# A change to a kernel

A Trainium2 kernel in raw Bass. Each change is traced through the code before it is run; then its result is given, and at the end why.

## The inputs

From the reference program:

~~~python
D_MODEL = 1024
BATCH = 1
SEQ = 512
DEPTH = 1
CTX_LEN = 256
GRID_W = 64
EXPAND = 2
D_INNER = EXPAND * D_MODEL
D_FOURIER = D_INNER // 4
FOURIER_GROUP = 64
N_FOURIER_GROUPS = D_FOURIER // FOURIER_GROUP
D_SSD = D_INNER - D_FOURIER
SSD_HEAD_DIM = 64
N_SSD_HEADS = D_SSD // SSD_HEAD_DIM
N_BC_GROUPS = 4
HEADS_PER_GROUP = N_SSD_HEADS // N_BC_GROUPS
D_STATE = 128
CONV_K = 3
CONV_CH = D_SSD + 2 * N_BC_GROUPS * D_STATE
CHUNK = 128
D_PROJ = 2 * D_FOURIER + D_SSD + CONV_CH + 2 * N_SSD_HEADS
PROJ_SPLITS = (D_FOURIER, 2 * D_FOURIER, 2 * D_FOURIER + D_SSD, 2 * D_FOURIER + D_SSD + CONV_CH)
EPS = 1e-6
DEPTH_2 = 2
HEAD_DIM = 64
HG_HEADS = 4
HG_WIDTH = HG_HEADS * HEAD_DIM
HG_CHUNK = 64
ATT_HEADS = 8
ATT_KV_HEADS = 2
ATT_WIDTH = ATT_HEADS * HEAD_DIM
ATT_KV_WIDTH = ATT_KV_HEADS * HEAD_DIM
WINDOW = 128
ROPE_THETA = 10000.0
SG_GROUPS = 4
SG_WIDTH = SG_GROUPS * HEAD_DIM
SG_CHUNK = 128
MIX_WIDTH = HG_WIDTH + ATT_WIDTH + SG_WIDTH
D_FF = 2816
N_NORMS = 8
def setup_inputs(seed=0):
    out = dict(first_inputs(seed))
    for name, value in second_inputs(seed + 1).items():
        if name != "x":
            out[name + "_2"] = value
    return out
def setup_inputs(seed=0):
    import zlib
    import numpy as np
    out = dict(_drawn_inputs(seed))
    spreads = {}
    factors = {'ctx': 8.0,
     'c_ctx': 8.0,
     'conv_b': 4.689,
     'd_skip': 4.04,
     'ssd_norm_w': 2.971,
     'b_fourier': 24.215,
     'attn_sinks_2': 8.0,
     'sg_ln_gain_2': 3.16,
     'hgrn_norm_gain_2': 3.584}
    for name, (base, spread) in spreads.items():
        noise = np.random.default_rng([zlib.crc32(name.encode()), seed]).standard_normal(out[name].shape)
        drawn = base * np.exp(spread * noise) if base else spread * noise
        out[name] = __import__('jax').numpy.asarray(drawn.astype(out[name].dtype))
    for name, factor in factors.items():
        out[name] = (out[name] * factor).astype(out[name].dtype)
    return out
~~~

## The kernel

This version passes the check below. Parts that the changes do not touch are left out, as marked.

~~~python
from contextlib import ExitStack
import numpy as np
import concourse.bass as bass
from concourse import mybir
F32 = mybir.dt.float32
F32R = mybir.dt.float32r
I32 = mybir.dt.int32
U8 = mybir.dt.uint8
ALU = mybir.AluOpType
ACT = mybir.ActivationFunctionType
AX = mybir.AxisListType
P = 128
SEQ = 512
CTX = 256
D = 1024
# ... lines 16 to 18 left out
UNIT = 8
# ... lines 20 to 28 left out
D_FOUR = 512
D_SSD = 1536
HEADS = 24
GROUPS = 4
GRID_W = 64
ROWS = SEQ // GRID_W
FT4 = D_FOUR // P
# ... lines 36 to 47 left out
    first, tile, block, tiles = {}, {}, 0, 0
    for name, n, k in stages:
        first[name], tile[name] = block, tiles
# ... lines 51 to 56 left out
        self.nc, self.ctx, self.counted = nc, ctx, counted
        self.sems, self.n, self.values, self.freed = {}, {}, {}, {}
# ... lines 59 to 63 left out
    def done(self, name, *keys, bank_of=None):
        s = self.sem(name)
        self.n[name] += 1
        for key in keys:
            assert (name, key) not in self.values, (name, key)
            self.values[name, key] = self.n[name]
        if bank_of is not None:
            self.freed[bank_of] = (name, self.n[name])
        return s, 1
    def after(self, name, key):
        if self.counted is None:
            return self.sem(name), 1
        return self.sem(name), self.counted[0][name, key]
# ... lines 77 to 82 left out
C_ID, C_ONE, C_BLK, C_ROT, C_TRI, C_NEGF, C_NEGB = range(0, 7 * P, P)
# ... lines 84 to 86 left out
C_COLS = C_SEL + 1
def fixed_tables():
    p, f = np.arange(P)[:, None], np.arange(P)[None, :]
    table = np.zeros((P, C_COLS), np.float32)
# ... lines 91 to 107 left out
    part = 2 * np.pi * np.outer(c, c) / 64
# ... lines 109 to 123 left out
def build(nc, a, out, counted, stages, blocks=(1, 2)):
    first_block, first_tile, units = stream_plan(stages)
    ctx = ExitStack()
    with ctx:
        ev = Events(nc, ctx, counted)
        done, after, bank_free = ev.done, ev.after, ev.bank_free
        base = -(-nc.sbuf_base // 32) * 32
        def at(name, offset, shape, dt=F32):
            return nc.alloc_sbuf_tensor_at(name, [P, *shape], dt, offset=base + offset)
        def loads(*names):
            return {n: ctx.enter_context(nc.semaphore(f"loaded_{n}")) for n in names}
        KB = 1024
# ... lines 136 to 142 left out
        CONST = 96 * KB
        DYN = CONST + 15 * KB
        table = at("table", CONST, [C_COLS])
# ... lines 146 to 152 left out
        inv_rms = at("inv_rms", CONST + 11 * KB, [SEQ])
        sq_sum = at("sq_sum", CONST + 13 * KB, [SEQ])
        tmp = [at(f"tmp{i}", DYN + 88 * KB + 2 * KB * i, [SEQ]) for i in range(3)]
# ... lines 156 to 161 left out
        MX = DYN + 39 * KB
# ... lines 163 to 166 left out
        k_dec = at("k_dec", MX + 16 * KB, [2, SEQ])
        hg_att = at("hg_att", MX + 20 * KB, [4, SEQ])
        k_tok = at("k_tok", MX + 28 * KB, [2, 4, P])
        v_tok = at("v_tok", MX + 32 * KB, [2, 4, P])
        state = at("state", MX + 36 * KB, [3, 2, P])
        tot = at("tot", MX + 48 * KB, [2, 4])
# ... lines 173 to 182 stand in the diff
        sg_o = at("sg_o", MX + 10 * KB, [2, SEQ])
        ln_sq = at("ln_sq", MX + 14 * KB, [2, SEQ])
        ctx_raw = at("ctx_raw", DYN + 56 * KB, [KT, CTX])
        ctx_hi = at("ctx_hi", DYN + 40 * KB, [KT, CTX], F32R)
# ... lines 187 to 202 left out
        cum = at("cum", CONST + 7 * KB, [SEQ + CTX])
        dft_c = at("dft_c", CONST + 10 * KB, [2 * P])
        u_in = at("u_in", 80 * KB, [FT4, SEQ])
        h0 = [at("h0_f", 88 * KB, [D_SSD]), at("h0_b", DYN + 64 * KB, [D_SSD])]
        dft_t = at("dft_t", 48 * KB, [2, 4, SEQ])
# ... lines 208 to 213 stand in the diff
        decay = [d[:, 0:4 * SEQ].rearrange("p (i t) -> p i t", t=SEQ) for d in decay_all]
        decay_d = [d[:, :].rearrange("p (i t) -> p i t", t=SEQ + P)[:, :, 0:P] for d in decay_all]
        c_dec = [at(f"c_dec{i}", DYN + (76 - 4 * i) * KB, [2, SEQ]) for i in range(2)]
# ... lines 217 to 230 left out
        ident = table[:, C_ID:C_ID + P]
# ... lines 232 to 234 left out
        banks = ctx.enter_context(nc.psum_tensor("banks", [P, 8, SEQ], F32))
        bank = [banks[:, i] for i in range(8)]
        acc = bank[:4]
        norm_bank = bank[4]
        mix_bank = bank[5:]
        turn_bank = [norm_bank, mix_bank[2]]
# ... lines 241 to 273 left out
        def _(act):
# ... lines 275 to 284 left out
            def tile_ready(stage, m, k):
                last = (first_block[stage] + (m + 1) * k - 1) // UNIT
                high_parts(last + SLOTS)
                act.wait_ge(*after("product", (stage, m)))
            def squares(name, q, k, src, bank_of=None):
# ... lines 290 to 292 left out
                act.activation(dst, src, ACT.Square).then_inc(*done(name, (q, k), bank_of=bank_of))
            def norm_in(q, gain):
                for k in range(KT):
                    act.wait_ge(*after("h_new", (q, k)))
# ... lines 297 to 313 stand in the diff
                act.wait_ge(*after("z", (layer, 3)))
                act.activation(gate_b[:, :, :], z[:, 2:4], ACT.Sigmoid)
                act.activation(key_k[:, :, :], z[:, 2:4], ACT.Sigmoid, scale=-1.0).then_inc(*done("hg_sig", layer))
# ... lines 317 to 324 left out
                act.activation(q_dec[:, :, :], q_dec[:, :, :], ACT.Ln).then_inc(*done("hg_ln", layer))
# ... lines 326 to 334 left out
                act.activation(gate_b[:, :, :], gate_b[:, :, :], ACT.Exp).then_inc(*done("hg_exp", (layer, "end")))
                for g in range(2):
                    act.wait_ge(*after("hg_kt", (layer, g)))
                    act.activation(k_tok[:, g], bank[4 + g][:].rearrange("p (n f) -> p n f", f=P), ACT.Copy)\
                        .then_inc(*done("hg_ktok", (layer, g)))
                for g in range(2):
                    act.wait_ge(*after("hg_o", (layer, g)))
# ... lines 342 to 348 stand in the diff
            def attention(layer):
                act.wait_ge(*after("att_vt", layer))
                act.activation(va_tok[:, :, :], mix_bank[2][:].rearrange("p (n f) -> p n f", f=P), ACT.Copy)\
# ... lines 352 to 358 stand in the diff
                                       accum_out=st[:, 3, e:e + 1])
                    act.activation(st[:, 4], st[:, 2], ACT.Exp).then_inc(*done("att_exp", (layer, i)))
                def turned(i):
                    k0 = 1 if i % 4 == 0 else 0
                    act.wait_ge(*after("att_turned", (layer, i)))
                    act.activation(probs_t[i % 2][:, :, k0:], turn_bank[i % 2][:].rearrange(
                        "p (e k f) -> p e k f", e=2, f=P)[:, :, k0:], ACT.Copy).then_inc(*done("att_pt", (layer, i)))
# ... lines 366 to 375 left out
            def gating(layer):
                act.wait_ge(*after("z", (layer, IN_T - 1)))
# ... lines 378 to 384 stand in the diff
                                   ACT.Copy).then_inc(*done("sg_tok", (layer, g)))
# ... lines 386 to 388 left out
            def first_block_act():
                act.dma_start(h[:, :, :], a["x"].rearrange("p (k t) -> p k t", t=SEQ)).then_inc(ld["h"], 16)
                act.dma_start(par1[:, :], a["par1"]).then_inc(ld["par1"], 16)
                act.dma_start(ctx_raw[:, :, :], a["ctx"].rearrange("p (k t) -> p k t", t=CTX)).then_inc(ld["ctx"], 16)
# ... lines 393 to 397 left out
                act.activation(c_hi[:, :, :], c_silu[:, :, :], ACT.Copy).then_inc(*done("c_high", 0))
                high_parts(SLOTS)
                act.wait_ge(ld["h"], 16)
                act.activation(x_sq[:, :, :], h[:, :, :], ACT.Square).then_inc(*done("x_sq", "x"))
# ... lines 402 to 409 stand in the diff
                    act.wait_ge(*after("in_scaled", (k, 0)))
                    act.activation(xhi[:, k], x_scaled[:, k], ACT.Identity, bias=mod[:, k, 0:1])\
# ... lines 412 to 415 left out
                for m in range(IN1A_T):
                    tile_ready("in1a", m, KT)
                    t = first_tile["in1a"] + m
                    if m == DT0:
                        act.activation(dt_raw[:, 0:SEQ], acc[t % 4][:], ACT.Identity, bias=par1[:, P1_DTB:P1_DTB + 1])\
                            .then_inc(*done("dt_raw", 0, bank_of=t))
                        act.activation(dt_raw[:, SEQ:], ctx_bank[0][:, 0:CTX], ACT.Identity,
                                       bias=par1[:, P1_DTB:P1_DTB + 1]).then_inc(*done("dt_raw", 1))
# ... lines 424 to 447 left out
                for i in range(4):
                    act.wait_ge(*after("four_tok", i))
                    b = 4 + 2 * (i % 2)
                    act.activation(four_tok[:, i].rearrange("p (a j) c f -> p a (j c f)", a=2), banks[:, b:b + 2, :], ACT.Copy)\
                        .then_inc(*done("four_tok_out", i))
                for j in range(FT4):
                    act.wait_ge(*after("four", 3))
# ... lines 455 to 472 stand in the diff
                act.dma_start(h[:, :, :], a["x"].rearrange("p (k t) -> p k t", t=SEQ)).then_inc(ld["x_again"], 16)
                act.dma_start(tmp[0][:].bitcast(I32), a["positions"].broadcast_to([P, SEQ])).then_inc(ld["pos"], 16)
                turn_angles()
                for m in range(KT):
# ... lines 477 to 483 stand in the diff
                act.wait_ge(*after("conv", m))
                if m >= C0:
                    act.activation(c_x[:, n], buf[:, 0:SEQ], ACT.Silu, bias=b).then_inc(*done("conv_out", m))
                elif m < XS0:
                    act.activation(b_x[:, n], buf[:, 0:SEQ], ACT.Silu, bias=b)
                    act.activation(buf[:, SEQ:], buf[:, SEQ:], ACT.Silu, bias=b).then_inc(*done("conv_out", m))
                else:
                    act.activation(buf[:, :], buf[:, :], ACT.Silu, bias=b).then_inc(*done("conv_out", m))
# ... lines 492 to 517 left out
            def head(hd):
                rf, rb = bank[2 * (hd % 2)], bank[2 * (hd % 2) + 1]
                e, dg = decay[hd % 2], diag[hd % 2]
                act.wait_ge(*after("ssd_diag", hd))
                if hd >= 2:
                    act.wait_ge(*after("ssd_y", hd - 2))
                for i in range(4):
                    bf, bb = bias_tok[:, i, hd:hd + 1], bias_tok[:, i, HEADS + hd:HEADS + hd + 1]
                    if i < 3:
                        act.activation(e[:, i, (i + 1) * P:], rf[:, (i + 1) * P:], ACT.Exp, bias=bf)
                    if i:
                        act.activation(e[:, i, 0:i * P], rb[:, 0:i * P], ACT.Exp, bias=bb)
# ... lines 530 to 537 stand in the diff
                    act.activation(tmp[t][:], zs[:, 3 * g + t], ACT.Square).then_inc(*done("ssd_sq", (g, t)))
            eps = small[:, 0:1]
            act.dma_start(table[:, :], a["table"]).then_inc(ld["table"], 16)
            act.dma_start(masks_f[:, :, :], a["masks"].rearrange("p (l f) -> p l f", f=P)).then_inc(ld["masks"], 16)
            act.dma_start(par2[:, :, :], a["par2"].rearrange("l p c -> p l c")).then_inc(ld["par2"], 16)
            if 1 not in blocks:
                act.dma_start(tmp[0][:].bitcast(I32), a["positions"].broadcast_to([P, SEQ])).then_inc(ld["pos"], 16)
                act.dma_start(h[:, :, :], a["x"].rearrange("p (k t) -> p k t", t=SEQ)).then_inc(ld["h"], 16)
            act.wait_ge(*after("prepared", "logits"))
            act.activation(small[:, 8:12], small[:, 8:12], ACT.Exp).then_inc(*done("prepared_act", "logits"))
# ... lines 548 to 555 left out
                high_parts(SLOTS)
            for layer in range(DEPTH):
# ... lines 558 to 564 stand in the diff
                            tile_ready(gu, 2 * j + 1, KT)
                            act.wait_ge(*after("gate_scaled", (q, j)))
                            act.activation(tmp[0][:], tmp[0][:], ACT.Silu).then_inc(*done("silu", (q, j)))
                            act.wait_ge(*after("act_formed", (q, j)))
                            act.activation(act_hi[:, j], tmp[1][:], ACT.Copy).then_inc(*done("act_high", (q, j)))
# ... lines 570 to 578 left out
                    else:
# ... lines 580 to 584 left out
                        for m in range(KT):
                            tile_ready(("gate", layer), m, KT)
                            act.wait_ge(*after("gate2_scaled", (layer, m)))
                            act.activation(y_dyn[:, m], tmp[m % 2][:], ACT.Sigmoid)\
                                .then_inc(*done("gate2", (layer, m)))
                        for m in range(KT):
# ... lines 591 to 603 stand in the diff
                    if k > 1:
                        v.wait_ge(*after("sq_added", (name, q, k - 1)))
                    v.tensor_tensor(sq_sum[:], sq_sum[:], tmp[1 + k % 2][:], ALU.add)\
                        .then_inc(*done("sq_added", (name, q, k)))
# ... lines 608 to 614 stand in the diff
                    if k < KT and q_post == "first":
                        v.scalar_tensor_tensor(h[:, k], h[:, k], gain_post[:, k:k + 1], inv_rms[:],
                                               ALU.mult, ALU.mult).then_inc(*done("h_new", (q_pre, k)))
                    elif k < KT and q_post is not None:
                        if k:
                            v.wait_ge(*after("h_new", (q_pre, k - 1)))
# ... lines 621 to 623 left out
                        v.tensor_tensor(h[:, k], h[:, k], tmp[0][:], ALU.add)\
                            .then_inc(*done("h_new", (q_pre, k)))
                    if k and q_pre != "last":
                        v.wait_ge(*after("x_high", (q_pre, k - 1)))
                        v.scalar_tensor_tensor(xlo[:, k - 1], h[:, k - 1], gain_pre[:, k - 1:k],
# ... lines 629 to 636 stand in the diff
                    .then_inc(*done("mix_low", (layer, t)))
            def hgrn(layer):
                v.memset(hg_att[:, :, :], 0.0)
                v.memset(k_dec[:, :, :], 0.0)
# ... lines 641 to 705 left out
                for g in range(2):
                    v.wait_ge(*after("hg_kv", (layer, g)))
                    for n in range(3):
                        for e in range(2):
# ... lines 710 to 713 left out
                            else:
                                v.wait_ge(*after("hg_state", (layer, g, n - 1, e)))
                                v.scalar_tensor_tensor(state[s, n, g, s], state[s, n - 1, g, s],
# ... lines 717 to 723 stand in the diff
                        .then_inc(*done("hg_normed", (layer, g)))
# ... lines 725 to 729 left out
            def attention(layer):
                for i in range(5):
# ... lines 732 to 735 left out
                    v.tensor_tensor(tmp[0][:], zi, cos_t[:], ALU.mult)
                    v.tensor_tensor(tmp[1][:], acc[i % 4][:], sin_t[:], ALU.mult)\
                        .then_inc(*done("att_rot_terms", (layer, i)))
                    v.wait_ge(*after("att_rot_terms", (layer, i)))
# ... lines 740 to 750 stand in the diff
                    v.wait_ge(*after("att_masked", (layer, i)))
                    v.tensor_reduce(st[:, 0], sc[:, :, w0:], AX.X, ALU.max).then_inc(*done("att_max", (layer, i)))
                    v.wait_ge(*after("att_max", (layer, i)))
                    v.tensor_tensor(st[:, 0], st[:, 0], sink, ALU.max).then_inc(*done("att_max2", (layer, i)))
                    v.wait_ge(*after("att_max2", (layer, i)))
                    v.tensor_scalar(st[:, 1], st[:, 0], -1.0, None, ALU.mult)
# ... lines 757 to 763 stand in the diff
                    v.reciprocal(st[:, 6], st[:, 5]).then_inc(*done("att_rden", (layer, i)))
                    v.wait_ge(*after("att_rden", (layer, i)))
                    v.tensor_tensor(sc[:, :, w0:], sc[:, :, w0:], st[:, 6].unsqueeze(2).broadcast_to([P, 2, 2 * P - w0]),
# ... lines 767 to 774 left out
            def gating(layer):
                v.wait_ge(ld[f"mix{layer}"], 16)
                tri = table[:, C_TRI:C_TRI + P].unsqueeze(1).broadcast_to([P, 4, P])
                v.tensor_tensor(sg_w[:, :, :], mixpar[:, M2_SGW:M2_COLS].rearrange("p (g t) -> p g t", t=P), tri,
                                ALU.mult).then_inc(*done("sg_w", layer))
# ... lines 780 to 786 stand in the diff
                                           ALU.mult, ALU.mult).then_inc(*done("ln_out", (layer, g)))
                for g in range(2):
                    v.wait_ge(*after("sg_mixed", (layer, g)))
                    bias = mixpar[:, M2_SGB + g * P:M2_SGB + (g + 1) * P].unsqueeze(1).broadcast_to([P, 4, P])
# ... lines 791 to 798 left out
            def prepare():
                ready = lambda key: v.wait_ge(*after("prepared", key))
# ... lines 801 to 830 left out
            def prepare_angles():
# ... lines 832 to 843 left out
                for name, dst, turn in (("cos", cos_t, 0.25), ("sin", sin_t, 0.0)):
# ... lines 845 to 851 left out
                    src = tmp[2]
                    for n, c in enumerate((c1, c2, c3)):
# ... lines 854 to 856 left out
                        src = dst
# ... lines 858 to 862 left out
            def first_block_dve():
# ... lines 864 to 871 stand in the diff
                    .then_inc(*done("mod", 0))
                v.wait_ge(*after("mod", 0))
                v.scalar_tensor_tensor(in_scale[:, :, :], mod[:, KT:2 * KT], 1.0,
                                       par1[:, P1_NORM:P1_NORM + KT].unsqueeze(2).broadcast_to([P, KT, 2]),
                                       ALU.add, ALU.mult).then_inc(*done("in_scale", 0))
                v.wait_ge(*after("in_scale", 0))
                v.wait_ge(*after("inverse", "ctx"))
                def lows(k):
                    for c, (src, hi, lo) in enumerate(((x_scaled, xhi, xlo), (ctx_scaled, ctx_hi, ctx_lo))):
                        v.wait_ge(*after("in_high", (k, c)))
                        v.scalar_tensor_tensor(lo[:, k], src[:, k], mod[:, k, c:c + 1], hi[:, k].bitcast(F32),
                                               ALU.add, ALU.subtract).then_inc(*done("in_low", (k, c)))
# ... lines 884 to 894 left out
                for d in range(2):
                    if d:
                        v.wait_ge(*after("state", (0, GROUPS - 1)))
# ... lines 898 to 903 left out
                for j in range(FT4):
                    v.wait_ge(*after("four_high", j))
                    v.tensor_tensor(four_lo[:, j], bank[4 + j], four_hi[:, j].bitcast(F32), ALU.subtract)\
                        .then_inc(*done("four_low", j))
                for m in range(FT4):
                    t = first_tile["four"] + m
# ... lines 910 to 924 stand in the diff
                    v.wait_ge(*after("mix1_high", t))
                    v.tensor_tensor(mix1_lo(t), mix1(t), mix1_hi(t).bitcast(F32), ALU.subtract)\
# ... lines 927 to 938 left out
            def convolve(m):
# ... lines 940 to 945 left out
                src = acc[t % 4][:].rearrange("p (y x) -> p y x", x=GRID_W)
                dst = buf[:, 0:SEQ].rearrange("p (y x) -> p y x", x=GRID_W)
                v.tensor_scalar(dst, src, w[:, 4:5], None, ALU.mult).then_inc(*done("conv_tap", (m, 4)))
                last = 4
# ... lines 950 to 1005 left out
            def masked_diagonals(hd):
                v.wait_ge(*after("ssd_rows", hd))
                for d, neg in enumerate((C_NEGF, C_NEGB)):
                    ins = v.tensor_tensor(diag[hd % 2][:, d], bank[2 * (hd % 2) + d].rearrange("p (i f) -> p i f", f=P),
                                          table[:, neg:neg + P].unsqueeze(1).broadcast_to([P, 4, P]), ALU.add)
                ins.then_inc(*done("ssd_diag", hd))
            def head(hd):
                e, ed, dg = decay[hd % 2], decay_d[hd % 2], diag[hd % 2]
                v.wait_ge(*after("ssd_exp", hd))
                v.tensor_tensor(ed, ed, dg[:, 1], ALU.add).then_inc(*done("ssd_sum", hd))
                v.wait_ge(*after("ssd_sum", hd))
                if hd % 6 == 0:
                    v.wait_ge(*after("cbt", (hd // 6, 3)))
                v.tensor_tensor(e[:, :, :], e[:, :, :], cbt[:, :, :], ALU.mult).then_inc(*done("ssd_cb", hd))
                v.wait_ge(*after("ssd_cb", hd))
                v.scalar_tensor_tensor(ed, ident.unsqueeze(1).broadcast_to([P, 4, P]), par1[:, P1_D + hd:P1_D + hd + 1],
                                       ed, ALU.mult, ALU.add).then_inc(*done("ssd_m", hd))
                v.wait_ge(*after("ssd_row_exp", hd))
                cd = c_dec[hd % 2][:, :, :]
                v.tensor_tensor(cd, cd, c_x[:, hd // 6].unsqueeze(1).broadcast_to([P, 2, SEQ]), ALU.mult)\
                    .then_inc(*done("ssd_c", hd))
            def gate_tile(t):
# ... lines 1028 to 1034 stand in the diff
                                           ALU.mult, ALU.mult).then_inc(*done("mix1", FT4 + t))
            prepare()
# ... lines 1037 to 1111 left out
        def _(pe):
# ... lines 1113 to 1148 left out
            def hgrn(layer):
# ... lines 1150 to 1179 left out
                for g in range(2):
                    pe.wait_ge(*after("hg_state", (layer, g, 2, 1)))
                    for n in range(4):
# ... lines 1183 to 1186 left out
                        for e in range(2):
                            s = slice(64 * e, 64 * e + 64)
                            mm = pe.matmul(acc[2 + g][s, cs], v_tok[:, g, n, s], hg_att[:, 2 * g + e, cs],
# ... lines 1190 to 1193 left out
            def attention(layer):
# ... lines 1195 to 1200 left out
                def score(i):
                    t, n = divmod(i, 4)
                    if i == 0:
                        pe.wait_ge(*after("att_roped", (layer, 4)))
                    if i >= 2:
                        pe.wait_ge(*after("att_masked", (layer, i - 2)))
                    w0 = P if n == 0 else 0
                    for e in range(2):
                        s = slice(64 * e, 64 * e + 64)
                        mm = pe.matmul(acc[2 * (i % 2) + e][:, w0:2 * P], z[s, 8 + t, n * P:(n + 1) * P],
                                       z[s, 12, (n - 1) * P + w0:(n + 1) * P], start=True, stop=True)
                    mm.then_inc(*done("att_scores", (layer, i)))
                def turn_probs(i):
                    pe.wait_ge(*after("att_probs", (layer, i)))
                    if i >= 2:
                        pe.wait_ge(*after("att_pt", (layer, i - 2)))
# ... lines 1217 to 1223 stand in the diff
                    pe.wait_ge(*after("att_pt", (layer, i)))
                    if n == 0 and t >= 2:
                        pe.wait_ge(*after("mix_low", (layer, 2 + t - 2)))
                    k0 = 1 if n == 0 else 0
                    for e in range(2):
                        s = slice(64 * e, 64 * e + 64)
                        for k in range(k0, 2):
                            mm = pe.matmul(mix_bank[t % 2][s, n * P:(n + 1) * P], va_tok[:, n - 1 + k, s],
# ... lines 1232 to 1244 stand in the diff
                for g in range(2):
                    mm = pe.matmul(mix_bank[0][:], ones, z[:, 16 + g], start=(g == 0), stop=(g == 1))
                mm.then_inc(*done("ln_mean", layer))
                sum_features((layer, "ln"), after("ln_sq", layer), mix_bank[1][:], [ln_sq[:, 0], ln_sq[:, 1]])
# ... lines 1249 to 1253 left out
                for g in range(2):
                    for n in range(4):
                        for e in range(2):
                            s, f = slice(64 * e, 64 * e + 64), (2 * g + e) * 64
                            mm = pe.matmul(mix_bank[2 * g][s, n * P:(n + 1) * P], sg_tok[:, n, f:f + 64], sg_w[:, 2 * g + e],
                                           start=True, stop=True)
                    mm.then_inc(*done("sg_mixed", (layer, g)))
            def first_block_pe():
# ... lines 1262 to 1264 left out
                for m in range(ADA_T):
# ... lines 1266 to 1268 left out
                    for k in range(KT):
# ... lines 1270 to 1272 left out
                        mm = pe.matmul(dst, w_l, c_hi[:, k], start=False, stop=(k == KT - 1))
# ... lines 1274 to 1286 left out
            def in_tile(stage, m, with_ctx):
                t, u = first_tile[stage] + m, first_block[stage] // UNIT + m
                dst, cdst = acc[t % 4][:], ctx_bank[m % 2][:, 0:CTX]
                if counted and t - 4 >= ADA_T:
                    pe.wait_ge(*bank_free(t - 4))
# ... lines 1292 to 1298 stand in the diff
                        pe.wait_ge(*after("in_low", (k, 1)))
                    w_h, w_l = whi[:, u % SLOTS, k], wlo[:, u % SLOTS, k]
                    first, last = k == 0, k == KT - 1
                    pe.matmul(dst, w_h, xhi[:, k], start=first, stop=False)
# ... lines 1303 to 1307 left out
                    mm = pe.matmul(dst, w_l, xhi[:, k], start=False, stop=last)
                mm.then_inc(*done("product", ("unit", u), (stage, m)))
            def turn_conv(m):
# ... lines 1311 to 1316 left out
                for i in range(2):
                    mm = pe.transpose(mix_bank[2][:, i * P:(i + 1) * P], buf[:, SEQ + i * P:SEQ + (i + 1) * P], ident)
                mm.then_inc(*done("conv_turned", m))
            def states():
# ... lines 1321 to 1323 left out
                for i in range(2):
                    mm = pe.transpose(bank[5][:, i * P:(i + 1) * P], dt[1][:, SEQ + i * P:SEQ + (i + 1) * P], ident)
                mm.then_inc(*done("dt_turned", 0))
                for d in range(2):
                    pe.wait_ge(*after("ctx_weighted", d))
                    for g in range(GROUPS):
                        if d:
                            pe.wait_ge(*after("h0", (0, g)))
                        for i in range(2):
                            mm = pe.matmul(bank[4 + g][:, 0:384], ctx_b_tok[:, i, g * P:(g + 1) * P],
                                           ctx_weighted[:, i, g * 384:(g + 1) * 384], start=(i == 0), stop=(i == 1))
                        mm.then_inc(*done("state", (d, g)))
            def fourier():
                pe.wait_ge(ld["dft_c"], 16)
                pe.wait_ge(*after("h0", (1, GROUPS - 1)))
                for i in range(4):
                    if i >= 2:
                        pe.wait_ge(*after("four_tok_out", i - 2))
                    for j in range(FT4):
                        mm = pe.matmul(bank[4 + 2 * (i % 2) + j // 2][:, (j % 2) * 2 * P:(j % 2 + 1) * 2 * P],
                                       u_in[:, j, i * P:(i + 1) * P], dft_c[:, :], start=True, stop=True)
                    mm.then_inc(*done("four_tok", i))
                pe.wait_ge(*after("four_tok_out", 3))
                pe.wait_ge(ld["dft_t"], 16)
                for j in range(FT4):
                    for n in range(8):
                        c, i = n % 2, n // 2
                        mm = pe.matmul(bank[4 + j], four_tok[:, i, j, c], dft_t[:, c, i], start=(n == 0), stop=(n == 7))
                    mm.then_inc(*done("four", j))
            def ssd():
                def rows(hd):
# ... lines 1355 to 1365 stand in the diff
                        if i >= 2:
                            pe.wait_ge(*after("cbt", (g, i - 2)))
                        elif i == 0 and g:
                            pe.wait_ge(*after("ssd_cb", 6 * g - 1))
                        pe.matmul(bank[6 + i % 2], b_x[:, g, i * P:(i + 1) * P], c_x[:, g], start=True, stop=True)\
                            .then_inc(*done("cb", (g, i)))
                def y(hd):
# ... lines 1373 to 1380 left out
                    for d in range(2):
                        mm = pe.matmul(dst, h0[d][:, s], c_dec[hd % 2][:, d], start=False, stop=(d == 1))
                    mm.then_inc(*done("ssd_y", hd))
# ... lines 1384 to 1394 stand in the diff
                    if hd % 6 == 5 and hd + 1 < HEADS:
                        cb((hd + 1) // 6)
                group_sum(GROUPS - 1)
            pe.wait_ge(ld["table"], 16)
# ... lines 1399 to 1419 left out
def blocks_of(w, rows=None):
# ... lines 1421 to 1505 left out
~~~

## The check

Each version is built for the chip and then run in the instruction-level simulator with its race detector on. The run must end, and the outputs must be finite and agree with the reference within bounds. A version can fail by a data race, a semaphore race, a deadlock, NaN or inf, wrong values, a read of memory that it has not written, or a refusal by the build. The simulator fills memory that was never written with NaN and refuses most reads of bytes that still belong to an earlier tile. The race detector takes semaphore waits and drains, with what follows from them, as order. Queue order serves between TensorE's matmuls and transposes, except in the row-tile case below; on another engine it does not order a compute instruction's write after an earlier compute instruction's read, whatever the distance. It also counts as data races, when nothing orders them, two engines on one PSUM bank and 32-partition quadrant, reads included; two matmuls from different row tiles of one tiling mode into one bank and quadrant; and two Pool instructions in which different Q7 cores both read or both write the same 16 partitions, the cores being counted from each operand's start partition. A wait on an engine's compute instruction covers its earlier compute instructions. Most reads of SBUF or PSUM bytes last written under another tensor's name are refused, padding included.

## Change 1, to the kernel above

~~~diff
--- before.py
+++ after.py
@@ -173,10 +173,10 @@
         e_tot = at("e_tot", MX + 48 * KB + 32, [2, 4])
         hg_o = at("hg_o", MX + 40 * KB, [2, SEQ])
         va_tok = at("va_tok", MX, [4, P])
-        scores = [at(f"scores{i}", MX + 2 * KB * (1 + i), [2, 2 * P]) for i in range(2)]
+        scores = [at(f"scores{i}", MX + 2 * KB * (8 + i), [2, 2 * P]) for i in range(3)]
         probs_t = [at(f"probs_t{i}", MX + 2 * KB * (3 + i), [2, 2, P]) for i in range(2)]
         att_o = [at(f"att_o{i}", MX + 2 * KB * (5 + i), [SEQ]) for i in range(2)]
-        stat = [at(f"stat{i}", MX + 14 * KB + 64 * i, [7, 2]) for i in range(2)]
+        stat = [at(f"stat{i}", MX + 14 * KB + 64 * i, [7, 2]) for i in range(3)]
         ln_x = at("ln_x", MX, [2, SEQ])
         sg_tok = at("sg_tok", MX + 4 * KB, [4, 2 * P])
         sg_w = at("sg_w", MX + 8 * KB, [4, P])
@@ -208,6 +208,9 @@
         four_tok = at("four_tok", 64 * KB, [4, FT4, 2, P])
         four_hi = at("four_hi", 80 * KB, [FT4, SEQ], F32R)
         four_lo = at("four_lo", DYN + 71 * KB, [FT4, SEQ], F32R)
+        cum_hi = at("cum_hi", 80 * KB, [SEQ], F32R)
+        cum_lo = at("cum_lo", 82 * KB, [SEQ], F32R)
+        ident_r = at("ident_r", 84 * KB, [P], F32R)
         cbt = at("cbt", 48 * KB, [4, SEQ])
         diag = [at(f"diag{i}", (56 + 4 * i) * KB, [2, 4, P]) for i in range(2)]
         decay_all = [at(f"decay{i}", (64 + 8 * i) * KB, [4 * (SEQ + P)]) for i in range(2)]
@@ -297,17 +300,20 @@
                     act.activation(xhi[:, k], h[:, k], ACT.Copy, scale=gain[:, k:k + 1])\
                         .then_inc(*done("x_high", (q, k)))
                     squares("h_sq", q, k, h[:, k])
-            def root(key, n, src=None, dst=None):
+            def inverse_root(key, n, src=None, dst=None):
+                dst = inv_rms[:] if dst is None else dst
                 act.wait_ge(*after("summed", key))
-                act.activation(inv_rms[:] if dst is None else dst, norm_bank[:] if src is None else src,
-                               ACT.Sqrt, scale=1.0 / n, bias=eps).then_inc(*done("root", key))
+                act.activation(dst, norm_bank[:] if src is None else src, ACT.Ln, scale=1.0 / n, bias=eps)\
+                    .then_inc(*done("log", key))
+                act.wait_ge(*after("log", key))
+                act.activation(dst, dst, ACT.Exp, scale=-0.5).then_inc(*done("inverse", key))
             def y_out(stage, q, k, y):
                 for m in range(KT):
                     tile_ready(stage, m, k)
                     t = first_tile[stage] + m
                     act.activation(y[:, m], acc[t % 4][:], ACT.Copy).then_inc(*done("y_copied", (q, m)))
                     squares("y_sq", q, m, acc[t % 4][:], bank_of=t)
-                root(("post", q), D)
+                inverse_root(("post", q), D)
             def mix_high(layer, t, src):
                 act.activation(xhi[:, t], src, ACT.Copy).then_inc(*done("mix_high", (layer, t)))
             def hgrn(layer):
@@ -342,7 +348,7 @@
                     act.activation(hg_o[:, g], acc[2 + g][:], ACT.Copy).then_inc(*done("hg_o_copied", (layer, g)))
                     act.activation(diff[:, g], acc[2 + g][:], ACT.Square).then_inc(*done("hg_o_sq", (layer, g)))
                 for g in range(2):
-                    root((layer, "hg", g), 64, mix_bank[g][:], k_dec[:, g])
+                    inverse_root((layer, "hg", g), 64, mix_bank[g][:], k_dec[:, g])
                 for g in range(2):
                     act.wait_ge(*after("mix_out", (layer, g)))
                     mix_high(layer, g, hg_o[:, g])
@@ -352,7 +358,7 @@
                     .then_inc(*done("att_vtok", layer))
                 def exps(i):
                     w0 = P if i % 4 == 0 else 0
-                    st, sc = stat[i % 2], scores[i % 2]
+                    st, sc = stat[i % 3], scores[i % 3]
                     act.wait_ge(*after("att_shift", (layer, i)))
                     for e in range(2):
                         act.activation(sc[:, e, w0:], sc[:, e, w0:], ACT.Exp, bias=st[:, 1, e:e + 1],
@@ -378,7 +384,7 @@
                 act.activation(z[:, 14:18], z[:, 14:18], ACT.Gelu_apprx_tanh).then_inc(*done("gelu", layer))
                 act.wait_ge(*after("ln_x", layer))
                 act.activation(ln_sq[:, :, :], ln_x[:, :, :], ACT.Square).then_inc(*done("ln_sq", layer))
-                root((layer, "ln"), 2 * P, mix_bank[1][:], tmp[0][:])
+                inverse_root((layer, "ln"), 2 * P, mix_bank[1][:], tmp[0][:])
                 for g in range(2):
                     act.wait_ge(*after("sg_vt", (layer, g)))
                     act.activation(sg_tok[:, :, g * P:(g + 1) * P], acc[g][:].rearrange("p (n f) -> p n f", f=P),
@@ -402,8 +408,8 @@
                 act.wait_ge(ld["ctx"], 16)
                 act.activation(ctx_sq[:, :, :], ctx_raw[:, :, :], ACT.Square).then_inc(*done("x_sq", "ctx"))
                 act.wait_ge(*after("eps", 0))
-                root("x", D)
-                root("ctx", D, mix_bank[0][:, 0:CTX], sq_sum[:, 0:CTX])
+                inverse_root("x", D)
+                inverse_root("ctx", D, mix_bank[0][:, 0:CTX], sq_sum[:, 0:CTX])
                 for m in range(ADA_T):
                     tile_ready("ada", m, KT)
                 for k in range(KT):
@@ -455,18 +461,21 @@
                     act.activation(four_hi[:, j], bank[4 + j], ACT.Copy).then_inc(*done("four_high", j))
                 for m in range(FT4):
                     tile_ready("four", m, FT4)
+                act.activation(cum_hi[:], cum[:, 0:SEQ], ACT.Copy)
+                act.activation(ident_r[:], ident, ACT.Copy).then_inc(*done("cum_high", 0))
                 for g in range(GROUPS):
-                    for i in range(4):
-                        act.wait_ge(*after("cb", (g, i)))
-                        act.activation(cbt[:, i], bank[6 + i % 2], ACT.Copy).then_inc(*done("cbt", (g, i)))
                     for hd in range(6 * g, 6 * g + 6):
                         head(hd)
+                        if hd % 6 == 0:
+                            for i in range(4):
+                                act.wait_ge(*after("cb", (g, i)))
+                                act.activation(cbt[:, i], bank[6 + i % 2], ACT.Copy).then_inc(*done("cbt", (g, i)))
                         if hd % 6 == 1 and g:
                             group_squares(g - 1)
                         if hd % 6 == 2 and g:
-                            root(("ssd", g - 1), 3 * P, bank[6], inv_rms[:])
+                            inverse_root(("ssd", g - 1), 3 * P, bank[6], inv_rms[:])
                 group_squares(GROUPS - 1)
-                root(("ssd", GROUPS - 1), 3 * P, bank[6], inv_rms[:])
+                inverse_root(("ssd", GROUPS - 1), 3 * P, bank[6], inv_rms[:])
                 for t in range(MIX_T):
                     act.wait_ge(*after("mix1", MIX_T - 1))
                     act.activation(mix1_hi(t), mix1(t), ACT.Copy).then_inc(*done("mix1_high", t))
@@ -477,7 +486,7 @@
                     tile_ready("out1", m, MIX_T)
                     act.wait_ge(*after("residual", m))
                     squares("res_sq", "first", m, h[:, m])
-                root("first", D)
+                inverse_root("first", D)
             def conv_out(m):
                 n = m - B0 if m < XS0 else m - XS0 if m < C0 else m - C0
                 buf, b = conv[m % 2], par1[:, P1_CB + m - B0:P1_CB + m - B0 + 1]
@@ -530,8 +539,8 @@
                     act.activation(e[:, i, i * P:(i + 1) * P], dg[:, 0, i], ACT.Exp, bias=bf)
                     ins = act.activation(dg[:, 1, i], dg[:, 1, i], ACT.Exp, bias=bb)
                 ins.then_inc(*done("ssd_exp", hd))
-                act.activation(c_dec[hd % 2][:, 0], rf, ACT.Exp)
-                act.activation(c_dec[hd % 2][:, 1], rb, ACT.Exp).then_inc(*done("ssd_row_exp", hd))
+                act.activation(c_dec[hd % 2][:, :, :], banks[:, 2 * (hd % 2):2 * (hd % 2) + 2], ACT.Exp)\
+                    .then_inc(*done("ssd_row_exp", hd))
             def group_squares(g):
                 for t in range(3):
                     act.wait_ge(*after("ssd_gated", 3 * g + t))
@@ -558,7 +567,7 @@
                 for s in range(4):
                     q = (layer, s)
                     norm_in(q, par2[:, layer, P2_NORM + 16 * s:P2_NORM + 16 * s + KT])
-                    root(("pre", q), D)
+                    inverse_root(("pre", q), D)
                     if s in (0, 2):
                         gu = ("gu", layer, s // 2)
                         for j in range(FT):
@@ -591,13 +600,10 @@
                             tile_ready(("proj", layer), m, PLE_T)
                             act.wait_ge(*after("y_formed", (q, m)))
                             squares("y_sq", q, m, y_dyn[:, m])
-                        root(("post", q), D)
+                        inverse_root(("post", q), D)
             high_parts(units)
         @block.vector
         def _(v):
-            def inverse(key, dst):
-                v.wait_ge(*after("root", key))
-                v.reciprocal(dst, dst).then_inc(*done("inverse", key))
             def sq_add(name, q, k):
                 v.wait_ge(*after(name, (q, k)))
                 if k:
@@ -608,7 +614,6 @@
             def boundary(q_post, y, q_pre, gain_post, gain_pre):
                 if q_post is not None:
                     post = q_post if q_post == "first" else ("post", q_post)
-                    inverse(post, inv_rms[:])
                 for k in range(KT + 1):
                     if k == 0 and q_post is not None:
                         v.wait_ge(*after("inverse", post))
@@ -629,8 +634,6 @@
                                                xhi[:, k - 1].bitcast(F32), ALU.mult, ALU.subtract)\
                             .then_inc(*done("x_low", (q_pre, k - 1)))
                         sq_add("h_sq", q_pre, k - 1)
-                if q_pre != "last":
-                    inverse(("pre", q_pre), inv_rms[:])
             def mix_low(layer, t, src):
                 v.wait_ge(*after("mix_high", (layer, t)))
                 v.tensor_tensor(xlo[:, t], src, xhi[:, t].bitcast(F32), ALU.subtract)\
@@ -717,7 +720,6 @@
                                                        e_tot[s, g, n:n + 1], kv, ALU.mult, ALU.add)\
                                     .then_inc(*done("hg_state", (layer, g, n, e)))
                 for g in range(2):
-                    inverse((layer, "hg", g), k_dec[:, g])
                     v.wait_ge(*after("inverse", (layer, "hg", g)))
                     v.wait_ge(*after("hg_o_copied", (layer, g)))
                     v.tensor_tensor(hg_o[:, g], hg_o[:, g], k_dec[:, g], ALU.mult)\
@@ -740,11 +742,11 @@
                     v.tensor_tensor(zi, tmp[0][:], tmp[1][:], ALU.add).then_inc(*done("att_roped", (layer, i)))
                 def shifts(i):
                     t, w0 = i // 4, P if i % 4 == 0 else 0
-                    st, sc = stat[i % 2], scores[i % 2]
+                    st, sc = stat[i % 3], scores[i % 3]
                     sink = par2[:, layer, P2_SINK + 2 * t:P2_SINK + 2 * t + 2]
                     v.wait_ge(*after("att_scores", (layer, i)))
-                    if i >= 2:
-                        v.wait_ge(*after("att_turned", (layer, i - 2)))
+                    if i >= 3:
+                        v.wait_ge(*after("att_turned", (layer, i - 3)))
                     mask = table[:, C_AMASK + w0:C_AMASK + 2 * P].unsqueeze(1).broadcast_to([P, 2, 2 * P - w0])
                     v.scalar_tensor_tensor(sc[:, :, w0:], banks[:, 2 * (i % 2):2 * (i % 2) + 2, w0:2 * P],
                                            SCALE, mask, ALU.mult, ALU.add).then_inc(*done("att_masked", (layer, i)))
@@ -757,7 +759,7 @@
                     v.tensor_tensor(st[:, 2], sink, st[:, 0], ALU.subtract).then_inc(*done("att_shift", (layer, i)))
                 def probabilities(i):
                     w0 = P if i % 4 == 0 else 0
-                    st, sc = stat[i % 2], scores[i % 2]
+                    st, sc = stat[i % 3], scores[i % 3]
                     v.wait_ge(*after("att_exp", (layer, i)))
                     v.tensor_tensor(st[:, 5], st[:, 3], st[:, 4], ALU.add).then_inc(*done("att_den", (layer, i)))
                     v.wait_ge(*after("att_den", (layer, i)))
@@ -780,7 +782,6 @@
                 v.wait_ge(*after("ln_mean", layer))
                 v.scalar_tensor_tensor(ln_x[:, :, :], mix_bank[0][:].unsqueeze(1).broadcast_to([P, 2, SEQ]), -1.0 / (2 * P),
                                        z[:, 16:18], ALU.mult, ALU.add).then_inc(*done("ln_x", layer))
-                inverse((layer, "ln"), tmp[0][:])
                 v.wait_ge(*after("inverse", (layer, "ln")))
                 for g in range(2):
                     v.scalar_tensor_tensor(ln_x[:, g], ln_x[:, g], par2[:, layer, P2_LN + g:P2_LN + g + 1], tmp[0][:],
@@ -864,8 +865,6 @@
                 v.wait_ge(*after("c_high", 0))
                 v.tensor_tensor(c_lo[:, :, :], c_silu[:, :, :], c_hi[:, :, :].bitcast(F32), ALU.subtract)\
                     .then_inc(*done("c_low", 0))
-                inverse("x", inv_rms[:])
-                inverse("ctx", sq_sum[:, 0:CTX])
                 v.wait_ge(*after("product", ("ada", ADA_T - 1)))
                 v.tensor_tensor(mod[:, :, :], bank[7][:, 0:2 * ADA_T].rearrange("p (m c) -> p m c", c=2),
                                 par1[:, P1_ADA:P1_ADA + ADA_T].unsqueeze(2).broadcast_to([P, ADA_T, 2]), ALU.add)\
@@ -910,15 +909,19 @@
                     v.wait_ge(*after("product", ("four", m)))
                     v.scalar_tensor_tensor(zf[:, m], acc[t % 4][:], par1[:, P1_BF + m:P1_BF + m + 1], zf[:, m],
                                            ALU.add, ALU.mult).then_inc(*done("mix1", m, bank_of=t))
-                for hd in range(HEADS + 1):
-                    if hd < HEADS:
-                        masked_diagonals(hd)
-                    if hd:
-                        head(hd - 1)
-                        if (hd - 1) % 2 and hd > 2:
-                            gate_tile((hd - 1) // 2 - 1)
-                        if (hd - 1) % 6 == 3 and hd > 6:
-                            group_norm((hd - 1) // 6 - 1)
+                v.wait_ge(*after("cum_high", 0))
+                v.tensor_tensor(cum_lo[:], cum[:, 0:SEQ], cum_hi[:].bitcast(F32), ALU.subtract)\
+                    .then_inc(*done("cum_low", 0))
+                masked_diagonals(0)
+                masked_diagonals(1)
+                for hd in range(HEADS):
+                    head(hd)
+                    if hd + 2 < HEADS:
+                        masked_diagonals(hd + 2)
+                    if hd % 2 and hd > 1:
+                        gate_tile(hd // 2 - 1)
+                    if hd % 6 == 3 and hd > 6:
+                        group_norm(hd // 6 - 1)
                 gate_tile(ST - 1)
                 group_norm(GROUPS - 1)
                 for t in range(MIX_T):
@@ -1028,7 +1031,6 @@
                 v.wait_ge(*after("ssd_y", 2 * t + 1))
                 v.tensor_tensor(zs[:, t], zs[:, t], bank[4 + t % 2], ALU.mult).then_inc(*done("ssd_gated", t))
             def group_norm(g):
-                inverse(("ssd", g), inv_rms[:])
                 v.wait_ge(*after("inverse", ("ssd", g)))
                 for t in range(3 * g, 3 * g + 3):
                     v.scalar_tensor_tensor(zs[:, t], zs[:, t], par1[:, P1_SSD + t:P1_SSD + t + 1], inv_rms[:],
@@ -1217,7 +1219,7 @@
                     for e in range(2):
                         for k in range(1 if i % 4 == 0 else 0, 2):
                             c = (2 * e + k) * P
-                            mm = pe.transpose(turn_bank[i % 2][:, c:c + P], scores[i % 2][:, e, k * P:(k + 1) * P], ident)
+                            mm = pe.transpose(turn_bank[i % 2][:, c:c + P], scores[i % 3][:, e, k * P:(k + 1) * P], ident)
                     mm.then_inc(*done("att_turned", (layer, i)))
                 def values(i):
                     t, n = divmod(i, 4)
@@ -1232,13 +1234,15 @@
                                            probs_t[i % 2][:, e, k], start=(k == k0), stop=(k == 1))
                     mm.then_inc(*done("att_o", (layer, "part", i), *([(layer, t)] if n == 3 else [])))
                 pe.wait_ge(*after("att_vtok", layer))
-                for i in range(16 + 2):
+                score(0)
+                score(1)
+                for i in range(16 + 1):
+                    if i + 2 < 16:
+                        score(i + 2)
                     if i < 16:
-                        score(i)
-                    if 1 <= i <= 16:
-                        turn_probs(i - 1)
-                    if i >= 2:
-                        values(i - 2)
+                        turn_probs(i)
+                    if i:
+                        values(i - 1)
             def gating(layer):
                 pe.wait_ge(*after("gelu", layer))
                 pe.wait_ge(*after("mix_low", (layer, 5)))
@@ -1292,7 +1296,7 @@
                 if with_ctx and m >= 2:
                     pe.wait_ge(*(after("dt_raw", 1) if m == 2 else after("conv", m - 2)))
                 elif with_ctx and m == 0:
-                    pe.wait_ge(*after("root", "ctx"))
+                    pe.wait_ge(*after("inverse", "ctx"))
                 pe.wait_ge(unit_split, u + 1)
                 for k in range(KT):
                     if m == 0 and stage == "in1a":
@@ -1355,11 +1359,12 @@
                     if hd >= 2:
                         pe.wait_ge(*after("ssd_row_exp", hd - 2))
                     elif hd == 0:
-                        pe.wait_ge(*after("mix1", FT4 - 1))
+                        pe.wait_ge(*after("cum_low", 0))
                     for d in range(2):
-                        r = C_ID + d * HEADS + hd
-                        mm = pe.matmul(bank[2 * (hd % 2) + d], table[:, r:r + 1].broadcast_to([P, P]), cum[:, 0:SEQ],
-                                       start=True, stop=True)
+                        r = d * HEADS + hd
+                        one_row = ident_r[:, r:r + 1].broadcast_to([P, P])
+                        for n, part in enumerate((cum_hi, cum_lo)):
+                            mm = pe.matmul(bank[2 * (hd % 2) + d], one_row, part[:], start=(n == 0), stop=(n == 1))
                     mm.then_inc(*done("ssd_rows", hd))
                 def cb(g):
                     for i in range(4):
@@ -1384,11 +1389,12 @@
                 def group_sum(g):
                     sum_features(("ssd", g), after("ssd_sq", (g, 2)), bank[6], [tmp[t][:] for t in range(3)])
                 pe.wait_ge(*after("four_low", 3))
+                rows(0)
+                rows(1)
                 cb(0)
-                rows(0)
                 for hd in range(HEADS):
-                    if hd + 1 < HEADS:
-                        rows(hd + 1)
+                    if hd + 2 < HEADS:
+                        rows(hd + 2)
                     if hd % 6 == 2 and hd > 6:
                         group_sum(hd // 6 - 1)
                     y(hd)
~~~

### Trace

1. Hunks in order.
- `scores` goes from 2 to 3 buffers at MX+16/18/20 KB; `stat` goes from 2 to 3 at MX+14 KB, 64 B apart.
- `cum_hi`, `cum_lo`, `ident_r` are new, at 80, 82 and 84 KB.
- `root` (ACT Sqrt) plus `inverse` (DVE reciprocal) become `inverse_root` (ACT Ln, then Exp with scale -0.5); calls are renamed and the DVE calls removed.
- ACT in the SSD part: two new copies, and the `cbt` copies move after `head(6g)`. The two `c_dec` Exps merge into one over two banks.
- DVE in the SSD part: `cum_lo` is added, and `masked_diagonals` runs two heads ahead.
- Attention: index `% 3`, wait on `att_turned` i-3, PE scores two ahead.
- `in_tile` waits on `inverse` "ctx". `rows` uses F32R hi/lo pairs and waits on `cum_low`; the PE order is rows(0), rows(1), cb(0).

2. Scores placement. Each is 2*256*4 = 2 KB, so 16..22 KB. `k_dec` holds 16..20 and `hg_att` 20..28. Is either still read when `att_masked` writes? PE reads `hg_att` in `hgrn`, before `score(0)` in its order, and DVE waits on `att_scores`. `k_dec` is last read by the DVE multiply that signals `hg_normed`. Then `mix_low` waits `mix_high`, which follows ACT's wait on `mix_out`. The lines producing `mix_out` are left out, but they transform `hg_o` after that multiply. Later `ln_sq` occupies 14..18 KB, over scores0 and `stat`. ACT writes it after `ln_x`, which waits `ln_mean`, PE work after `turn_probs(15)`. All three stats end at 14 KB + 184 B, clear of `att_o` ending at 14 KB.

3. Slot reuse in attention. i=0: slot 0, w0=128, and the transpose reads only k=1. i=3: slot 0 again, full width, waiting `att_turned` 0. i=4: slot 1, right half only. i=15: slot 0, waiting `att_turned` 12. `att_turned` follows `att_probs`, which follows `att_exp` and the stat reads, so the slot's stats are free too. Nothing unwritten is read.

4. Attention deadlock? PE runs score(0), score(1); trip 0: score(2) waits `att_masked` 0, then turn(0) waits `att_probs` 0. Trip 7: score(9) waits masked 7, turn(7), values(6). Trip 15: turn(15), values(14); trip 16: values(15). The relative order of turns and values is as before, turn(j) then values(j-1). Each new wait, `att_masked` i, is already implied by the `att_probs` i that follows in the same trip, so no new cycle arises. The DVE and ACT driving loops are left out. They gain only earlier scores and a looser wait. Score i+2 reuses the bank pair of i, which only `att_masked` i reads. Scores of e=0 and e=1 stay in different banks.

5. `inverse_root`. Ln writes dst and signals `log`; ACT waits `log`, then Exp in place signals `inverse`. exp(-0.5 ln(v)) is v^-0.5, the same value as 1/sqrt. v is a mean of squares plus eps, so Ln sees a positive number. Ln writes where and when Sqrt wrote, after `summed`. Exp adds one more write before any reader is released.

6. Removed DVE waits on `root`: boundary post, boundary pre, hg, ln, x, ctx, ssd. Printed readers keep waits on `inverse`: post at k == 0, hg, ln, "ctx", which covers "x" as an earlier ACT instruction, and `group_norm`. For "pre" the reader lines are left out. Could DVE now overtake? The tail of `boundary` waits `x_high` up to k=7, hence `h_new` 7; an early `memset` does not write h. Whether the pre readers wait is not printed. PSUM release through `inverse` still follows Ln, since ACT's later signal covers it.

7. New SSD buffers. `four_hi` is 80..88 KB. ACT writes `cum_hi` after `tile_ready("four", 3)`, so PE has read it; PE had waited on `four_low`, so DVE's reads are done as well. decay1 starts at 72 KB and is allocated 10 KB, to 82 KB, overlapping `cum_hi` by 2 KB. Is that overhang touched? `decay` takes 2048 elements, 72..80 KB. `decay_d` reaches 3*640+128 = 2048. The overhang is never accessed. `h0_f` begins at 88 KB, beyond `ident_r`.
The table and `cum` are ordered before ACT's copies: PE waited `ld["table"]` and DVE's `four_low` before the four product. `cum_high` sits on the second copy and covers the first.

8. `rows`. `ident_r` is a copy of `ident`, so `ident_r[:, r]` picks row r; the 1.0 is exact in F32R. hi (start) and lo (stop) add to `cum` nearly in full. Both operands are F32R written as F32R. rows(0) waits `cum_low`, a DVE instruction after `mix1` 3, so acc banks 0..3 are free, and rows(1) follows in PE order. cb(0) uses banks 6 and 7, freed by `four_low` 3.

9. SSD order. DVE: md(0), md(1), head(0), md(2), head(1), md(3), ... Does md(2) write diag0 while still read? head(0) waits `ssd_exp` 0 and then `ssd_sum` 0, covering ACT and DVE readers. rows(hd+2) waits `ssd_row_exp` hd, behind ACT's `ssd_diag` wait, so the bank pair is clear. The merged Exp writes 1024 elements from two adjacent banks, the order of `c_dec`; its slot was released by ACT's wait on `ssd_y` hd-2.

10. Cycle at hd=6: ACT head(6) needs diag 6 (DVE trip 4, rows(6) from PE trip 4) and y(4). PE after y(5) runs cb(1), waiting `ssd_cb` 5 and `cbt` (1,0), (1,1); ACT reaches these after head(6). DVE head(6) waits `cbt` (1,3). All move. `cbt` overwrites only after `cb` (1,0), hence after `ssd_cb` 5.
At hd=7..9: gate_tile(2) runs in DVE trip 7 after md(9), whose rows(9) needs row_exp 7, before ACT's squares. PE trip 8 issues rows(10), which needs ACT head(8), which comes before ACT waits for the sum. Then the sum runs on bank 6, whose last cbt reader precedes `ssd_sq`. DVE trip 9 normalises. hd=23: no rows, gate_tile(10), then gate_tile(11) and the last norm. No cycle.

11. `in_tile` with "ctx": the Exp works on `sq_sum` after Ln read the bank; waiting on it is stronger than needed and ACT reaches it before any ada wait.

12. Forecast: no fault stands in the printed lines. The riskiest new access is `cum_hi` over `four_hi`, closed by `tile_ready("four", m, FT4)`. What remains is the unseen readers of the pre-norm `inv_rms` and F32R rounding. The version should pass.

Verdict before the run: it passes the check (chance of passing: 85 in 100).

### Result

The version passed the check.

## Why change 1 passed

A near version deadlocked:

~~~text
DeadlockException: Deadlock detected!
simulate(): machine quiescent with 58 timeline(s) still parked — deadlock:
  core 0 I-20392: parked on SemWait { wait: SyncWait { sync_type: semaphore, id: 104, ant_name: Some("unit_split"), wait_mode: sem_ge_reg, wait_value: None, wait_reg: Some("SP_tmp_189") }, receive_overhead_ns: 0 }
  core 0 I-232: parked on SemWait { wait: SyncWait { sync_type: semaphore, id: 121, ant_name: Some("unit_high"), wait_mode: sem_ge_reg, wait_value: None, wait_reg: Some("Pool_tmp_229") }, receive_overhead_ns: 35 }
[cut]
~~~

From that version to this one:

~~~diff
--- before.py
+++ after.py
@@ -1390,7 +1390,7 @@
                     sum_features(("ssd", g), after("ssd_sq", (g, 2)), bank[6], [tmp[t][:] for t in range(3)])
                 pe.wait_ge(*after("four_low", 3))
-                cb(0)
                 rows(0)
                 rows(1)
+                cb(0)
                 for hd in range(HEADS):
                     if hd + 2 < HEADS:
~~~

The place most easily broken is the start of the SSD part. ACT now runs `head(hd)` before the `cbt` copies of each group, so `head(0)` comes first and waits on `ssd_diag` 0. DVE forms that in `masked_diagonals(0)`, which waits on `ssd_rows` 0. PE issues `rows(0)` and `rows(1)` ahead of `cb(0)`, and neither depends on a `cbt` copy, so the chain opens.

In the near version `cb(0)` came first. At i = 2 it waits on `after("cbt", (g, i - 2))`, that is `cbt` (0, 0). ACT issues that copy only after `head(0)`, which needs `ssd_rows` 0, queued on PE behind `cb(0)`. PE, ACT and DVE close a cycle. The printed message shows only waits on `unit_split` and `unit_high`, with registers `SP_tmp_189` and `Pool_tmp_229`. These are likely the weight stream stalled behind the cycle, whose own waits are not among the lines shown. The one differing place is the position of `cb(0)`.

The kernel before the change also had `cb(0)` before `rows(0)`. There ACT made all four `cbt` copies of a group before its heads. Later groups are safe because rows(6g) is issued in PE trip 6g-2, before `cb(g)`. The deciding rule comes from the code: each engine runs its instructions in program order, and these waits form a cycle.

The trace in hindsight. The forecast was right. The deciding place was only half covered. Step 10 traced the cycle question at hd=6, where rows(6) precedes `cb(1)`, and closed it correctly. For the start, step 1 listed "rows(0), rows(1), cb(0)" and step 8 checked only `cum_low` and the free banks. No step followed `cb(0)` at i = 2 to `cbt` (0, 0), ACT `head(0)` and `ssd_rows` 0, so "No cycle" lacked its riskiest case. Step 7's claim that `four_low` preceded the four product rests on left-out lines, as do step 2's `mix_out` and step 6's pre-norm readers. The pass settles those doubts, and the F32R rounding, for the simulator; a chip run is not shown.

To carry over. When a change moves one engine's PSUM evacuations behind other work, trace the first group's producer on the other engine: a producer that reuses its banks must not stand ahead of the instructions on which that other work depends.
